# A change to a kernel

A Trainium2 kernel in raw Bass. Each change is traced through the code before it is run; then its result is given, and at the end why.

## The inputs

From the reference program:

~~~python
D_MODEL = 1024
BATCH = 1
SEQ = 128
DEPTH = 2
DEC_BATCH = 1
DEC_SEQ = 256
PAST_LEN = 128
GRID_W = 64
C_CONV = 256
CONV_W = 31
C_FNO = 256
FNO_GROUPS = 4
FNO_GW = C_FNO // FNO_GROUPS
N_HEADS = 8
HEAD_DIM = 64
C_RWKV = N_HEADS * HEAD_DIM
G_RANK = 128
W_RANK = 64
A_RANK = 64
N_DIR = 2
N_BRANCH = 3
D_FF = 2816
N_EXPERTS = 8
TOP_K = 2
D_FF_E = 1408
N_DENSE = (DEPTH + 1) // 2
N_MOE = DEPTH // 2
RMS_EPS = 1e-6
LN_EPS = 1e-5
GN_EPS = 64e-5
OFF_CONV = 0
OFF_FNO = OFF_CONV + 2 * C_CONV
OFF_RWKV = OFF_FNO + C_FNO
N_SHIFT = 3 * C_RWKV + G_RANK + N_DIR * (W_RANK + A_RANK)
OFF_GATE = OFF_RWKV + N_SHIFT
D_IN = OFF_GATE + N_BRANCH * D_MODEL
kernel_name = "hybrid_conv_fnet_rwkv7_diffusion_step"
~~~

The reference program's inputs, by name, type and shape:

~~~text
x_prompt: float32 [1, 128, 1024]
x_sample: float32 [1, 256, 1024]
state_rwkv: float32 [1, 2, 2, 8, 64, 64]
c: float32 [1, 1024]
c_ctx: float32 [1024]
norm1: float32 [2, 1024]
norm2: float32 [2, 1024]
w_ada: float32 [2, 1024, 6144]
b_ada: float32 [2, 6144]
w_in: float32 [2, 1024, 5760]
dw_w: float32 [2, 31, 256]
dw_b: float32 [2, 256]
conv_ln_g: float32 [2, 256]
conv_ln_b: float32 [2, 256]
w_conv_out: float32 [2, 256, 1024]
w_fno_out: float32 [2, 256, 1024]
shift_mu: float32 [2, 1920]
g_up: float32 [2, 128, 512]
dec_w0: float32 [2, 2, 512]
dec_up: float32 [2, 2, 64, 512]
iclr_a0: float32 [2, 2, 512]
iclr_up: float32 [2, 2, 64, 512]
k_k: float32 [2, 512]
k_a: float32 [2, 512]
r_k: float32 [2, 8, 64]
gn_g: float32 [2, 512]
gn_b: float32 [2, 512]
w_rwkv_out: float32 [2, 512, 1024]
w_o: float32 [2, 1024, 1024]
ffn_w_gate: float32 [1, 1024, 2816]
ffn_w_up: float32 [1, 1024, 2816]
ffn_w_down: float32 [1, 2816, 1024]
w_router: float32 [1, 1024, 8]
b_router: float32 [1, 8]
moe_w_gate: float32 [1, 8, 1024, 1408]
moe_w_up: float32 [1, 8, 1024, 1408]
moe_w_down: float32 [1, 8, 1408, 1024]
final_norm: float32 [1024]
~~~

## The kernel

This version passes the check below. Parts that the changes do not touch are left out, as marked.

~~~python
from contextlib import ExitStack
import numpy as np
import concourse.bass as bass
from concourse import mybir
P = 128
DM, DEPTH = 1024, 2
TP, TS = 128, 256
T = TP + TS
SEG = ((0, TP), (TP, T))
KD = DM // P
GRID, CONV_W = 64, 31
CC, CF, CR = 256, 256, 512
# ... lines 13 to 18 left out
LEVELS = 5
NZ = 15
OFF_Z, OFF_G = 768, 2688
DFF, KF = 2816, 22
BRANCHES = (1, 0, 2)
# ... lines 24 to 30 stand in the diff
E_PIECES += [("moe_w_down", k, 1, 0, DM) for k in range(KE - 1)]
E_PIECES += [("moe_w_down", KE - 1, 1, h * DM // 2, DM // 2) for h in range(2)]
NPC = len(E_PIECES)
E_RAW, E_PARTS = NPC // 2, 4
E_AHEAD = E_PARTS - 1
# ... lines 36 to 41 stand in the diff
FILL = 4
F32R = mybir.dt.float32r
I32 = mybir.dt.int32
U32 = mybir.dt.uint32
ALU = mybir.AluOpType
ACT = mybir.ActivationFunctionType
AX = mybir.AxisListType
def tables():
    i = np.arange(P)
    out = {}
    out["ident"] = np.eye(P)
    out["ones"] = np.ones((P, P))
# ... lines 54 to 59 stand in the diff
    c = np.arange(HD)
    ang = 2 * np.pi * (np.outer(c, c) % HD) / HD
    for name, m in (("dft_c", np.cos(ang)), ("dft_s", np.sin(ang))):
        out[name] = np.kron(np.eye(2), m)
    for name, n in (("p", TP), ("s", TS)):
        t = np.arange(n)
        ang = 2 * np.pi * (np.outer(t, t) % n) / n
        scale = 1.0 / np.sqrt(n * HD)
        both = np.stack([np.cos(ang), -np.sin(ang)]) * scale
        out["time_" + name] = both.reshape(2, n // P, P, n).transpose(2, 1, 0, 3).reshape(P, -1)
    s, t = np.arange(C)[:, None], np.arange(C)[None, :]
    both = []
    for strict in (s < t, s > t):
        incl = strict | (s == t)
        both.append(np.concatenate([strict, incl, strict, incl], 1))
    out["pair_mask"] = np.tile(np.concatenate(both, 1), (2, 1))
    lev = []
    for m in range(LEVELS):
        b = 1 << m
        low = (s // (2 * b) == t // (2 * b)) & (s // b > t // b)
        lev += [low, low.T]
    out["level_mask"] = np.tile(np.concatenate(lev, 1), (2, 1))
# ... lines 82 to 88 stand in the diff
        at[k] = (n, v.shape[1])
        n += v.shape[1]
    return at, n
VEC = {
    "A": (("dw_w", 62), ("dw_b", 2), ("conv_ln_g", 2), ("conv_ln_b", 2), ("norm1", 8), ("norm2", 8)),
# ... lines 94 to 97 left out
R_CW, R_RK, R_CNT, R_SL, R_FL, R_PS, R_JL, R_TM = 180, 252, 276, 284, 356, 372, 388, 408
# ... lines 99 to 115 left out
def e_transposes(pe, s, transpose, psum, eprod, i, c):
# ... lines 117 to 120 left out
    for k in range(kn):
        last = transpose(psum[6 + c % 2][:, k * P:(k + 1) * P], eprod[:, (k0 + k) * P:(k0 + k + 1) * P])
# ... lines 123 to 129 left out
def e_rest(eng, s, e_raw, e_w, i, n):
    _, _, kn, _, w = E_PIECES[n % NPC]
    eng.wait_ge(s("e_rounded"), i * NPC + n + 1)
    wr, wl = (p[:, 0:kn * w] for p in e_w[n % E_PARTS])
    eng.tensor_tensor(wl, e_raw[n % E_RAW][:, 0:kn * w], wr.bitcast(F32), ALU.subtract).then_inc(s("e_rest"), 1)
def build(nc, dram, outs, marks):
    yp, ys, new_state = outs
    tcol, ncols = table_columns()
    with ExitStack() as ctx:
# ... lines 139 to 141 left out
        psum = [ctx.enter_context(nc.psum_tensor(f"bank{i}", [P, 512], F32)) for i in range(8)]
        used = {}
        def cut(name, start, n):
            used[name] = (start, start + n)
            assert start + n <= TOTAL, (name, start + n)
            return nc.alloc_sbuf_tensor_at(name, [P, n], F32, offset=base + 4 * start, align_bytes=4)[:, :]
        def parts(name, w, k, *starts):
            return [nc.alloc_sbuf_tensor_at(f"{name}_{part}", [P, k * w], F32R, offset=base + 4 * start, align_bytes=4)[:, :]
                    .rearrange("p (k t) -> p k t", k=k) for part, start in zip(("rounded", "rest"), starts)]
# ... lines 151 to 153 left out
        first = cut("first", o, n_first); o += n_first
# ... lines 155 to 193 left out
        agn1 = cut("agn1", used["BK"][0], NM * T)
# ... lines 195 to 197 left out
        xin = cut("xin", o, 3 * DM).rearrange("p (j d) -> p j d", j=3)
# ... lines 199 to 209 left out
        ada_at = {(l, g): cut(f"ada{l}_{g}", o + 512 * (g - 1) if g else used["adas"][0], 512)
# ... lines 211 to 218 left out
        assert ffn_at + (KF + 6) * T <= used["tok"][0] and used["kk"][1] - used["z"][0] >= KF * T
        ROUTER = TOTAL - 64 - NE
        assert o <= ROUTER, o
        wrt = cut("wrt", ROUTER, 64).rearrange("p (k e) -> p k e", k=KD)
        brt = cut("brt", ROUTER + 64, NE)
        at_ = lambda name: used[name][0]
        merged = [cut(f"merged{k}", at_("Tt") + (4 + k) * T if k < 4 else at_("kk") + (k - 4) * T, T) for k in range(KD)]
        h_parts = {
            "z": parts("h1", T, KD, at_("AR"), at_("BK")),
            "gate": parts("hg", T, KD, at_("AR"), at_("tok")),
            "ffn": parts("h2", T, KD, at_("tok"), at_("vtok")),
            "merged": parts("merged", T, KD, at_("z"), at_("z") + KD * T),
            "prod": parts("prod", T, KF, at_("z"), ffn_at),
        }
        assert at_("z") + 2 * KD * T <= used["cvT"][1]
        NSLOT = 3
        w_parts = [parts(f"weights{i}", P, 4, at_("St") + 1024 * i, at_("St") + 1024 * i + 512) for i in range(NSLOT)]
        branch_parts = [parts("fnp", T, 2, at_("low"), used["cq"][1]), parts("cvp", T, 2, at_("hT"), at_("hT") + 2 * T),
                        parts("yp", T, NM, at_("hT") + 4 * T, at_("Y"))]
        ring_r = [parts(f"ring{i}", 2 * SLOT // 4, 2, at_(f"ring{i}"))[0].rearrange("p a b -> p (a b)") for i in range(RING)]
# ... lines 239 to 253 stand in the diff
        rt_i = rt[:, 560:600].bitcast(I32)
# ... lines 255 to 261 stand in the diff
        BELOW_NORM = min(n for n in range(E_RAW) if used[f"e_raw{n}"][1] > used["sq"][0])
        assert used["e_raw0"][0] >= used["z"][0] + 2 * KD * T
        def tab(name):
            a, n = tcol[name]
            return first[:, a:a + n] if name in FIRST else second[:, a - n_first:a - n_first + n]
        ident, ones, heads, before, iota = (tab(k) for k in ("ident", "ones", "heads", "before", "iota"))
        pair_mask = tab("pair_mask").rearrange("p (d w) -> p d w", d=2)
        level_mask = tab("level_mask").rearrange("p (l w) -> p l w", l=2 * LEVELS)
        time_p = tab("time_p").rearrange("p (j k n) -> p j k n", j=1, k=2)
        time_s = tab("time_s").rearrange("p (j k n) -> p j k n", j=2, k=2)
        eps = {v: tab("eps")[:, i:i + 1] for i, v in enumerate((1e-6, 1e-5, 64e-5))}
# ... lines 273 to 276 left out
                for name, n in VEC[g]:
                    vat[name, l] = (2 * l + gi, r)
                    r += n
        def v(name, l, i=0, n=1):
            g, r = vat[name, l]
# ... lines 282 to 287 stand in the diff
                self.h, self.n = ctx.enter_context(nc.semaphore(name)), 0
        def sem(name):
            if name not in sems:
                sems[name] = Sem(name)
            return sems[name]
        def at(name, *key):
            return sem(name).h, marks.get((name,) + key, 1)
        class Counts:
            def __init__(self, steps):
                self.steps = steps
            def up(self, name, *key, by=1):
                s = sem(name)
                s.n += by
                marks[(name,) + key] = s.n
                if by == 1:
                    self.last = (s.h, s.n)
                return s.h, by
            def step(self):
                return self.up(self.steps)
            def read(self, *job):
                name = f"bank_free{marks.get(('bank',) + job, 0)}"
                self.last = at(name, *job)
                return sem(name).h, 1
# ... lines 311 to 318 left out
        def drained(*job):
            return at(f"bank_free{marks.get(('bank',) + job, 0)}", *job)
# ... lines 321 to 323 left out
        def add(key, src, last):
            blocks.append((key, src, last))
        def halves(key, w, c0, n, last):
            for half in range(2):
                add(key + (half,), cols(w, c0, n, 4 * half), last)
        def add_ada(l, chunks):
            for i in chunks:
                for half in range(2):
                    for j in range(2):
                        add(("ada", l, i, half, j), cols(dram["w_ada"][l], 512 * i + 256 * j, 256, 4 * half), ("ada", l, i, half))
        add_ada(0, range(4))
        for l in range(DEPTH):
# ... lines 336 to 342 left out
            for b in BRANCHES:
                w, k = (("w_conv_out", 2), ("w_fno_out", 2), ("w_rwkv_out", 4))[b]
                for i in range(4):
                    add(("bw", l, b, i, 0), cols(dram[w][l], 256 * i, 256, 0, k), ("br", l, b, 2 * i + 1))
                    halves(("gate", l, b, i), dram["w_in"][l], OFF_G + DM * b + 256 * i, 256, ("gate", l, b, 2 * i + 1))
# ... lines 348 to 395 left out
        def _(sp):
            S = Counts("sync_step")
            for n, (key, (src, k, w), last) in enumerate(blocks):
                if key[0] == "z" and key[2:] == (4, 0):
# ... lines 400 to 402 left out
                    for i, src_ in enumerate((dram["dec_up"][l].rearrange("d r c -> (d r) c"),
                                              dram["iclr_up"][l].rearrange("d r c -> (d r) c"), dram["g_up"][l])):
                        sp.dma_start(low[:, i, :], src_).then_inc(*S.up("low_in", l, by=16))
# ... lines 406 to 414 left out
                sp.dma_start(dst, src).then_inc(*S.up(f"block_in{n % RING}", *key, by=16))
            sp.wait_ge(*at("x_parts", "merged", DEPTH - 1, 3))
            def expert_weights(e, job):
                for n, (name, k0, kn, c0, w) in enumerate(E_PIECES):
                    if job is None and n == BELOW_NORM:
                        sp.wait_ge(*at("h2_ready", DEPTH - 1))
                    if n >= E_RAW and job is None:
                        sp.wait_ge(sem("e_rest").h, n - E_RAW + 1)
                    elif n >= E_RAW:
                        sp.wait_ge(sem("e_rest").h, job * NPC + n - E_RAW + 1)
                    elif job is not None:
                        sp.wait_ge(sem("e_rest").h, (job - 1) * NPC + n - E_RAW + NPC + 1)
                    src = dram[name][0, e].rearrange("(k p) n -> p k n", p=P)[:, k0:k0 + kn, c0:c0 + w]
                    dst = e_raw[n % E_RAW][:, 0:kn * w].rearrange("p (k n) -> p k n", k=kn)
                    sp.dma_start(dst, src).then_inc(sem(e_landed(n)).h, 16)
            expert_weights(0, None)
            sp.wait_ge(*at("jobs_ready"))
# ... lines 432 to 435 left out
            for n in range(E_AHEAD):
                sp.sem_inc(sem(e_landed(n)).h, 16)
            sp.wait_ge(sem("out_stored").h, 16 * 7)
        @block.tensor
        def _(pe):
# ... lines 441 to 456 left out
            def transpose(out, src, n=P):
                return pe.transpose(out, src, ident[0:n, 0:n])
            def mm(out, lhsT, rhs, start, stop):
                return pe.matmul(out, lhsT, rhs, start=start, stop=stop)
# ... lines 461 to 555 left out
            for l in range(DEPTH):
# ... lines 557 to 609 left out
                for m in range(NM):
# ... lines 611 to 614 left out
                    mm(b[:, 0:T], tab("spread")[g, :], ksq[g, 0, :], True, True).then_inc(*E.fill("kkn", l, m))
# ... lines 616 to 863 left out
            s = lambda name: sem(name).h
            pe.sem_inc(s("e_used"), 2)
# ... lines 866 to 870 left out
            def turn_tokens(ks):
                for k in ks:
                    b = begin("htok", k, use=HTOK_BANK[k])
# ... lines 874 to 876 left out
                    last.then_inc(*E.fill("htok", k))
            def h2_pair(g):
                return sem("h2_ready").h, marks.get(("h_even", DEPTH - 1, 1, g), 1)
# ... lines 880 to 886 left out
            for g in range(4):
                pe.wait_ge(*at("h_odd", DEPTH - 1, 1, g))
                pe.wait_ge(*h2_pair(g))
                for k in (2 * g, 2 * g + 1):
                    last = mm(logit[0:NE, 0:T], wrt[:, k, :], hT[:, k, :], k == 0, k == KD - 1)
            last.then_inc(*E.fill("logit"))
            pe.sem_inc(s("e_used"), E_PARTS - 2)
            turn_tokens(range(1))
            b = begin("logit_turned", use=2)
            for j in range(3):
                last = pe.transpose(b[:, j * NE:(j + 1) * NE], lgT[0:NE, j * P:(j + 1) * P], ident[0:NE, 0:NE])
# ... lines 898 to 903 left out
            ch = rt[:, 0:24]
            mm(b[:, 0:24], before, ch, True, False)
            mm(b[:, 8:24], ones, ch[:, 0:16], False, False)
            mm(b[:, 16:24], ones, ch[:, 0:8], False, False)
            for i in range(3):
                last = mm(b[:, 24:32], ones, ch[:, i * NE:(i + 1) * NE], False, i == 2)
# ... lines 910 to 912 left out
            def e_piece(i, n, x, k_out):
                _, k0, kn, _, w = E_PIECES[n]
                pe.wait_ge(s("e_rest"), i * NPC + n + 1)
                wr, wl = e_w[n % E_PARTS]
                for k in range(kn):
                    for c0 in range(0, w, 512):
                        cols_ = slice(k * w + c0, k * w + min(w, c0 + 512))
# ... lines 920 to 924 left out
                last.then_inc(s("e_used"), 1)
            def gather(h, part):
                for j in range(3):
                    last = mm(psum[2 + h][:, :], sel[:, j, :], hT_parts[part][:, j, h * 512:(h + 1) * 512],
# ... lines 929 to 946 stand in the diff
                    pe.wait_ge(s("e_ey"), i * 2 + 2)
                if n_ >= 2:
                    pe.wait_ge(s("e_sc_done"), i * 6 + n_ - 1)
                cols_ = slice(half * 512, (half + 1) * 512)
# ... lines 951 to 954 left out
            pe.wait_ge(s("e_sel"), 1)
            for h in range(2):
                gather(h, 0)
            for k in range(6):
# ... lines 959 to 965 stand in the diff
                pe.wait_ge(s("e_hG"), i * 2 + 2)
                for c in range(3):
                    pe.wait_ge(s("e_prod"), i * 3 + 3 + (1 if c == 2 else 0))
                    if c == 2:
                        slots(i)
                    for n in range(c * CHUNK_PIECES, (c + 1) * CHUNK_PIECES):
                        which = int(E_PIECES[n][0] == "moe_w_up")
# ... lines 973 to 978 stand in the diff
                        e_transposes(pe, s, transpose, psum, eprod, i, c - 1)
                for n in range(3 * CHUNK_PIECES, NPC):
# ... lines 981 to 999 stand in the diff
                    for k in range(4):
                        gate_col = mods[:, DEPTH - 1, 40 + 4 * half + k, t:t + 1].broadcast_to([P, P])
                        last = mm(psum[2 * t + half][:, k * P:(k + 1) * P], gate_col, ident, True, True)
            last.then_inc(*E.up("gate_rows"))
            for n_ in range(6):
                scatter(njobs, n_)
        @block.scalar
        def _(act):
            E = Counts("act_step")
            a = act.activation
            for i, name in enumerate(("c_ctx", "c")):
                act.dma_start(crow[8 * i:8 * i + 8, :], flat(dram[name]).rearrange("(r c) -> r c", c=P))\
                    .then_inc(*E.up("crow_in", by=16))
            act.dma_start(first, dram["tables"][:, 0:n_first]).then_inc(*E.up("first_in", by=16))
            for j in range(3):
                src = dram["x_prompt"][0] if j == 0 else dram["x_sample"][0][(j - 1) * P:j * P, :]
                act.dma_start(xin[:, j, :], src).then_inc(*E.up("x_in", by=16))
            def rows_in(l):
                for g in (2 * l, 2 * l + 1):
                    r = 0
                    for name, n in VEC["AB"[g % 2]]:
                        act.dma_start(rows[r:r + n, g, :], flat(dram[name][l]).rearrange("(r c) -> r c", c=P))\
                            .then_inc(*E.up(f"rows_in{l}", by=16))
                        r += n
            def load_state(l):
                sti = st_in.rearrange("p (h k) -> p h k", h=NH)
                for d in range(2):
                    act.dma_start(sti[64 * d:64 * d + 64, :, :], dram["state_rwkv"][0, l, d].rearrange("h v k -> v h k"))\
                        .then_inc(*E.up("st_in", l, by=16))
            def vectors(l):
                act.wait_ge(*filled("vec", l))
                for g in (2 * l, 2 * l + 1):
                    n = sum(r for _, r in VEC["AB"[g % 2]])
                    ins = a(vec[:, g, 0:n], bank("vec", l)[:, g * P:g * P + n], ACT.Copy)
# ... lines 1034 to 1040 left out
            for k in range(KD):
                act.wait_ge(*filled("xt", k))
                a(xT[:, k, :], bank("xt", k)[:, 0:T], ACT.Copy).then_inc(*E.read("xt", k))
            def ada_copies(l, groups):
                for g in groups:
                    act.wait_ge(*at("block_used", "ada", l, 4 * g + 3, 1))
                    a(ada_at[l, g], psum[4 + g][:, :], ACT.Copy).then_inc(*E.up("ada_copied", l, g))
# ... lines 1048 to 1067 left out
            def convert(n):
# ... lines 1069 to 1076 left out
                a(w_parts[n % NSLOT][0], raw, ACT.Copy).then_inc(*E.up("rounded_ready", *key))
# ... lines 1078 to 1089 left out
            def rounded(phase, l, g, src):
                a(h_parts[phase][0][:, 2 * g:2 * g + 2, :], src, ACT.Copy).then_inc(*E.up("x_rounded", phase, l, g))
            s = lambda name: sem(name).h
            def e_round(i, n0, n1):
                for n in range(n0, n1):
                    _, _, kn, _, w = E_PIECES[n % NPC]
                    act.wait_ge(s("e_used"), i * NPC + n + 1)
                    if n % NPC < E_AHEAD:
                        act.wait_ge(s(e_landed(n % NPC)), i * 16 + 16 * (n // NPC + 1))
                    elif n % E_RAW < E_AHEAD:
                        act.wait_ge(s(e_landed(n)), i * 16 + 16)
                    else:
                        act.wait_ge(s(e_landed(n)), i * (16 * NPC // E_RAW) + 16 * (n // E_RAW + 1))
                    a(e_w[n % E_PARTS][0][:, 0:kn * w], e_raw[n % E_RAW][:, 0:kn * w], ACT.Copy).then_inc(s("e_rounded"), 1)
# ... lines 1104 to 1119 left out
            for l in range(DEPTH):
                squares(l)
                if l == 0:
# ... lines 1123 to 1131 left out
                    act.dma_start(second, dram["tables"][:, n_first:ncols]).then_inc(*E.up("second_in", by=16))
                    act.dma_start(wrt, dram["w_router"][0].rearrange("(k p) e -> p k e", p=P)).then_inc(*E.up("router_in", by=16))
                    act.dma_start(brt, dram["b_router"].broadcast_to([P, NE])).then_inc(*E.up("router_in", by=16))
# ... lines 1135 to 1140 left out
                for m in range(NZ):
                    ahead("z", l, m)
                    act.wait_ge(*filled("z", l, m))
                    a(z[:, m, :], bank("z", l, m)[:, 0:T], ACT.Copy).then_inc(*E.read("z", l, m))
# ... lines 1145 to 1206 left out
                for m in range(2):
                    act.wait_ge(*filled("fno2", l, m))
                    a(fnT[:, m, :], bank("fno2", l, m)[:, 0:T], ACT.Copy).then_inc(*E.read("fno2", l, m))
                exps(0)
                for d in range(2):
                    if d == 1:
                        ada_copies(l, (1, 2))
                    for cp in range(NCP):
                        for i in range(3 if d == 0 else 2):
                            act.wait_ge(*filled("tok", l, d, cp, i))
                            dst = tok[:, i, cp, :] if i < 2 else vtok[:, cp, :]
                            a(dst, bank("tok", l, d, cp, i)[:, :], ACT.Copy).then_inc(*E.read("tok", l, d, cp, i))
# ... lines 1219 to 1224 left out
                    for lev in range(1, LEVELS + 1):
                        for u in range(NCP):
# ... lines 1227 to 1230 left out
                            a(Xs[n % 2], bank("X", l, d, lev, u)[:, :], ACT.Copy).then_inc(*E.read("X", l, d, lev, u))
# ... lines 1232 to 1234 left out
                    for i, step in enumerate(steps(d)):
# ... lines 1236 to 1239 left out
                        a(Wb[i % 2][q, :], bank("W", l, d, i)[q, :], ACT.Copy).then_inc(*E.read("W", l, d, i))
# ... lines 1241 to 1243 left out
                    if d == 0:
                        low_sigmoids(1, 0, range(2, NM))
                        low_sigmoids(1, 1, range(NM))
                        for cp in range(NCP):
# ... lines 1248 to 1250 left out
                            a(Y[:, cp, :], bank("Y", l, d, cp)[:, :], ACT.Copy).then_inc(*E.read("Y", l, d, cp))
# ... lines 1252 to 1256 left out
                    a(so, bank("sf", l, d)[0:64, :], ACT.Copy).then_inc(*E.read("sf", l, d))
                    act.wait_ge(*E.latest())
                    act.dma_start(new_state[0, l, d].rearrange("h v k -> v h k"), so.rearrange("p (h k) -> p h k", h=NH))\
                        .then_inc(*E.up("out_stored", "state", l, d, by=16))
                def branch_rounded(pos, src, g=0):
                    a(branch_parts[pos][0][:, 2 * g:2 * g + 2, :], src, ACT.Copy).then_inc(*E.up("branch_rounded", l, pos, g))
                def branch_convert(pos, m):
# ... lines 1264 to 1268 left out
                    a(high, raw, ACT.Copy).then_inc(*E.up("branch_high", l, pos, m))
# ... lines 1270 to 1276 left out
                for i in range(3 * KD):
# ... lines 1278 to 1317 left out
                    if b_ == 2 and m > 0:
                        act.wait_ge(*at("gated", l, 2, m - 1))
                        a(h_parts["merged"][0][:, m - 1, :], merged[m - 1], ACT.Copy).then_inc(*E.up("m_rounded", l, m - 1))
                act.wait_ge(*at("gated", l, 2, KD - 1))
                a(h_parts["merged"][0][:, KD - 1, :], merged[KD - 1], ACT.Copy).then_inc(*E.up("m_rounded", l, KD - 1))
# ... lines 1323 to 1335 left out
                if l == DEPTH - 1:
                    e_round(0, 0, 1)
                root(l, 1)
                if l == DEPTH - 1:
                    a(stat[:, 95:96], eps[1e-6], ACT.Sigmoid)
                    e_round(0, 1, 2)
                act.wait_ge(*at("modA_ready", l, 1))
                modulate(l, 1)
                if l % 2 == 0:
                    for m in range(KF + 1):
# ... lines 1346 to 1352 left out
                        if m > 0:
                            act.wait_ge(*drained("fu", l, m - 1))
                            a(h_parts["prod"][0][:, m - 1, :], fprod[(m - 1) % 3], ACT.Copy)\
# ... lines 1356 to 1361 left out
            for j in range(2):
                for half in range(2):
                    a(xtok[:, j, half * 512:(half + 1) * 512], bank("xtok", j, half)[:, :], ACT.Copy)\
                        .then_inc(*E.read("xtok", j, half))
            def round_tokens(ks):
                for k in ks:
                    act.wait_ge(*filled("htok", k))
                    flatk = hT_parts[0].rearrange("p j d -> p (j d)")[:, k * 512:(k + 1) * 512]
                    a(flatk, bank("htok", k)[:, :], ACT.Copy).then_inc(*E.up("htok_rounded", k))
            act.wait_ge(*at("out_stored", "state", DEPTH - 1, 1))
            e_round(0, 2, E_AHEAD)
            round_tokens(range(2))
            act.wait_ge(*at("chosen_ready"))
            for i in range(2):
# ... lines 1376 to 1391 stand in the diff
            act.wait_ge(*at("jobs_ready"))
            njobs = act.value_load(rt_i[0:1, 0:1], min_val=NE, max_val=NJOB)
            with act.Fori(0, njobs) as i:
                def e_turn(c):
                    act.wait_ge(s("e_pT_full"), i * 3 + c + 1)
                    src, dst, _ = e_turned(psum, eprodT, c)
                    a(dst, src, ACT.Copy).then_inc(s("e_pT"), 1)
                done = E_AHEAD
                for c, (c0, n) in enumerate(CHUNKS):
                    e_round(i, done, CHUNK_PIECES * (c + 1) + E_PARTS - 1)
                    done = CHUNK_PIECES * (c + 1) + E_PARTS - 1
                    act.wait_ge(s("e_used"), i * NPC + E_PARTS + CHUNK_PIECES * (c + 1))
                    act.wait_ge(s("e_prod"), i * 3 + 3 + c)
                    a(esig[:, 0:n], psum[2 * (c % 2)][:, 0:n], ACT.Sigmoid).then_inc(s("e_sig"), 1)
# ... lines 1406 to 1419 stand in the diff
                for half in range(2):
                    a(ey[0][:, half * 512:(half + 1) * 512], psum[4 + half][:, :], ACT.Copy, scale=wslot).then_inc(s("e_eyr"), 1)
            root_table()
            for j in range(3):
                act.wait_ge(*at("y_sum", j))
                a(htok[:, j, :], yacc[:, j, :], ACT.Square, accum_out=stat[:, 84 + j:85 + j]).then_inc(*E.up("y_squared", j))
                act.wait_ge(*at("y_squared", j))
                a(stat[:, 88 + j:89 + j], stat[:, 84 + j:85 + j], ACT.Sqrt, bias=eps[1e-6], scale=1.0 / DM)\
                    .then_inc(*E.up("y_root", j))
            for j in range(3):
                act.wait_ge(*at("y_ready", j))
                dst = yp[0] if j == 0 else ys[0][(j - 1) * P:j * P, :]
                act.dma_start(dst, yacc[:, j, :]).then_inc(*E.up("out_stored", "y", j, by=16))
        @block.vector
        def _(dve):
            E = Counts("dve_step")
            tt, ts, stt = dve.tensor_tensor, dve.tensor_scalar, dve.scalar_tensor_tensor
            M, A, SUB = ALU.mult, ALU.add, ALU.subtract
# ... lines 1438 to 1446 left out
            def normed(l, which, meanwhile=None):
# ... lines 1448 to 1454 left out
                for g in range(4):
# ... lines 1456 to 1465 left out
                    elif g == 2 and (which == 0 or l % 2 == 0):
                        rest("ffn" if which else "z", l, 1, hT[:, 2:4, :])
            def residual(job, l, gate, which):
                for m in range(KD):
# ... lines 1470 to 1478 left out
                    if job(m)[0] == "fdown":
                        if m < 4:
                            ins.then_inc(sem(f"bank_free{m}").h, 1)
# ... lines 1482 to 1513 left out
            for l in range(DEPTH):
# ... lines 1515 to 1584 left out
                def prep(d):
# ... lines 1586 to 1588 left out
                    for m in range(NM):
                        o_ = slice(m * T, (m + 1) * T)
                        dve.tensor_tensor_scan(tmp4[2][:, o_], tab("reset"), sg[:, o_], 0.0, M, A).then_inc(*E.step())
# ... lines 1592 to 1619 left out
                def later_decay():
                    for m in range(NM):
                        dve.wait_ge(*drained('low', l, 1, 0, m))
                        o_ = slice(m * T, (m + 1) * T)
                        dve.tensor_tensor_scan(cum1[:, o_], tab("reset"), dec1[:, o_], 0.0, M, A).then_inc(*E.step())
# ... lines 1625 to 1839 left out
            def group(a_, n, inner=NE):
                return rt[:, a_:a_ + n * inner].rearrange("p (j e) -> p j e", e=inner)
            lg = rt[:, R_LG:R_LG + 24]
            dve.wait_ge(*filled("logit"))
            dve.tensor_copy(lgT[0:NE, :], bank("logit")[0:NE, 0:T]).then_inc(*E.read("logit"))
            dve.wait_ge(*filled("logit_turned"))
            tt(group(R_LG, 3), bank("logit_turned")[:, 0:24].rearrange("p (j e) -> p j e", e=NE),
               brt.rearrange("p (j e) -> p j e", j=1).broadcast_to([P, 3, NE]), A).then_inc(*E.read("logit_turned"))
            dve.wait_ge(*E.latest())
            for j in range(3):
                dve.max(rt[:, R_MX + 8 * j:R_MX + 8 * j + 8], lg[:, 8 * j:8 * j + 8]).then_inc(*E.step())
            dve.wait_ge(*E.latest())
            mx = group(R_MX, 3)
            tt(rt[:, R_D:R_D + 3], mx[:, :, 0], mx[:, :, 1], SUB).then_inc(*E.step())
            for j in range(3):
                dve.max_index(rt[:, R_IX + 8 * j:R_IX + 8 * j + 8].bitcast(U32), rt[:, R_MX + 8 * j:R_MX + 8 * j + 8],
                                     lg[:, 8 * j:8 * j + 8]).then_inc(*E.step())
            dve.wait_ge(*E.latest())
            dve.tensor_copy(rt[:, R_IF:R_IF + 24], rt[:, R_IX:R_IX + 24].bitcast(U32)).then_inc(*E.step())
            dve.wait_ge(*E.latest())
            code8 = tab("code")[:, 0:NE]
            for i in range(2):
                tt(group(R_OH + 24 * i, 3), code8.rearrange("p (j e) -> p j e", j=1).broadcast_to([P, 3, NE]),
                   group(R_IF, 3)[:, :, i:i + 1].broadcast_to([P, 3, NE]), ALU.is_equal).then_inc(*E.step())
            dve.wait_ge(*E.latest())
            tt(rt[:, 0:24], rt[:, R_OH:R_OH + 24], rt[:, R_OH + 24:R_OH + 48], A).then_inc(*E.up("chosen_ready"))
            def token_rests(ks):
                for k in ks:
                    dve.wait_ge(*at("htok_rounded", k))
                    hi, lo = (p_.rearrange("p j d -> p (j d)")[:, k * 512:(k + 1) * 512] for p_ in hT_parts)
                    tt(lo, bank("htok", k)[:, :], hi.bitcast(F32), SUB).then_inc(*E.read("htok", k))
            token_rests(range(1))
            dve.wait_ge(*filled("rank"))
            rk = rt[:, R_RK:R_RK + 24]
            stt(rk, bank("rank")[:, 0:24], 1.0, rt[:, 0:24], A, M).then_inc(*E.step())
            cnt = rt[:, R_CNT:R_CNT + 8]
            dve.tensor_copy(cnt, bank("rank")[:, 24:32]).then_inc(*E.read("rank"))
            dve.wait_ge(*E.latest())
            by_slot = lambda a_: rt[:, a_:a_ + 72].rearrange("p (j t e) -> p j t e", j=3, t=3)
            for t in range(3):
                ts(by_slot(R_SL)[:, :, t, :], group(R_RK, 3), -1.0 - P * t, None, A).then_inc(*E.step())
            s = lambda name: sem(name).h
            def select_slots(code):
                for j in range(3):
                    ins = ts(sel[:, j, :], iota, rt[:, code(R_SL + 24 * j)], None, ALU.is_equal)
# ... lines 1885 to 1891 stand in the diff
            token_rests(range(1, 6))
            fl = rt[:, R_FL:R_FL + 16]
            for t in range(2):
                ts(fl[:, 8 * t:8 * t + 8], cnt, float(P * (t + 1)), None, ALU.is_gt).then_inc(*E.step())
            dve.wait_ge(*E.latest())
            dve.tensor_tensor_scan(rt[:, R_PS:R_PS + 16], ones[:, 0:16], fl, 0.0, M, A).then_inc(*E.step())
            dve.wait_ge(*E.latest())
            tt(rt[:, R_PS:R_PS + 16], rt[:, R_PS:R_PS + 16], fl, M).then_inc(*E.step())
            jl = rt[:, R_JL:R_JL + 17]
            dve.wait_ge(*E.latest())
            dve.tensor_reduce(jl[:, 0:1], rt[:, R_PS:R_PS + 16], AX.X, ALU.max).then_inc(*E.step())
            dve.wait_ge(*E.latest())
            ts(jl[:, 0:1], jl[:, 0:1], float(NE), None, A).then_inc(*E.step())
            dve.tensor_copy(jl[:, 1:9], code8).then_inc(*E.step())
            extra = group(R_TM, 8, 16)
            tt(extra, rt[:, R_PS:R_PS + 16].rearrange("p (q i) -> p q i", q=1).broadcast_to([P, 8, 16]),
               tab("code")[:, 1:9].rearrange("p (q i) -> p q i", i=1).broadcast_to([P, 8, 16]), ALU.is_equal).then_inc(*E.step())
            dve.wait_ge(*E.latest())
            tt(extra, extra, tab("code")[:, 8:24].rearrange("p (q i) -> p q i", q=1).broadcast_to([P, 8, 16]), M).then_inc(*E.step())
# ... lines 1911 to 1913 left out
            t1 = rt[:, R_TM:R_TM + 17]
            ts(t1, jl, float(NE), -float(NE), ALU.is_ge, M).then_inc(*E.step())
            ts(rt[:, R_TM + 32:R_TM + 49], jl, float(2 * NE), -float(NE), ALU.is_ge, M).then_inc(*E.step())
            dve.wait_ge(*E.latest())
            tt(t1, t1, rt[:, R_TM + 32:R_TM + 49], A).then_inc(*E.step())
# ... lines 1919 to 1921 left out
            dve.tensor_copy(rt_i[:, 1:17], t1[:, 1:17]).then_inc(*E.step())
            dve.tensor_copy(rt_i[:, 0:1], jl[:, 0:1]).then_inc(*E.step())
            dve.tensor_copy(rt_i[:, 17:34], jl).then_inc(*E.up("jobs_ready"))
            dve.wait_ge(*at("zeroed", "yacc"))
            dve.wait_ge(*at("zeroed", "wslot"))
            dve.wait_ge(*at("jobs_ready"))
            dve.sem_inc(s("e_prod"), 3)
            dve.sem_inc(s("e_eyr"), 2)
            njobs = dve.value_load(rt_i[0:1, 0:1], min_val=NE, max_val=NJOB)
# ... lines 1931 to 1940 left out
            def output_rest(i):
                for half in range(2):
                    dve.wait_ge(s("e_eyr"), i * 2 + half + 1)
                    cols_ = slice(half * 512, (half + 1) * 512)
                    stt(ey[1][:, cols_], psum[4 + half][:, :], wslot, ey[0][:, cols_].bitcast(F32), M, SUB).then_inc(s("e_ey"), 1)
            def e_rests(i, n0, n1):
                for n in range(n0, n1):
                    e_rest(dve, s, e_raw, e_w, i, n)
            for i in range(2):
                dve.wait_ge(*at("weights_ready", i))
            for i in range(2):
                oh = group(R_OH + 24 * i, 3)
                tt(oh, oh, group(R_P + 3 * i, 3, 1).broadcast_to([P, 3, NE]), M).then_inc(*E.step())
            dve.wait_ge(*E.latest())
            first_, second_ = (rt[:, R_OH + 24 * i:R_OH + 24 * i + 24].rearrange("p (j t e) -> p j t e", j=3, t=1)
# ... lines 1956 to 1965 stand in the diff
                    src, rounded_, dst = e_turned(psum, eprodT, c)
                    tt(dst, src, rounded_.bitcast(F32), SUB).then_inc(s("e_pT_rest"), 1)
                done = E_AHEAD
                output_rest(i)
                for c, (c0, n) in enumerate(CHUNKS):
                    for n_ in range(3 * c, 3 * c + 3 if c < 2 else 6):
# ... lines 1972 to 1977 stand in the diff
                    tt(esig[:, 0:n], esig[:, 0:n], psum[2 * (c % 2)][:, 0:n], M).then_inc(s("e_silu"), 1)
                    dve.wait_ge(s("e_silu"), i * 3 + c + 1)
# ... lines 1980 to 1990 stand in the diff
                hG_rest(i + 1)
                e_rests(i, GATHERED_AT + E_PARTS, NPC + E_AHEAD)
            output_rest(njobs)
            dve.wait_ge(*at("gate_rows"))
            dve.wait_ge(*at("fin_row_in"))
            dve.wait_ge(*drained("xtok", 2, 1))
            def scaled(j):
                for half in range(2):
                    add_output(njobs, 2 * j + half)
                for half in range(2):
                    y = yacc[:, j, half * 512:(half + 1) * 512]
                    dve.wait_ge(s("e_sc_done"), njobs * 6 + 2 * j + half + 1)
# ... lines 2003 to 2017 left out
        def _(pool):
            E = Counts("pool_step")
            def rests(*kinds, first=0, count=None):
                for n in phase_pieces(*kinds)[first:count]:
# ... lines 2022 to 2025 left out
            def add_square(l, which, k, m):
# ... lines 2027 to 2030 left out
                pool.tensor_tensor(sq[:, k, :], sq[:, k, :], sq[:, m, :], ALU.add).then_inc(*E.up("sq_added", l, which, k))
# ... lines 2032 to 2038 left out
            for l in range(DEPTH):
# ... lines 2040 to 2044 left out
                rests(("z", l), ("cf", l), first=NSLOT)
                pool.wait_ge(*filled("cf", l, 5))
                pool.memset(St, 0.0).then_inc(*E.up("St_zero", l))
                for d in range(2):
                    pool.wait_ge(*filled("pair", l, d, NCP - 1, NH // 2 - 1))
                    for u in range(NCP):
                        pool.tensor_copy(Tt[:, u, :, :], tab("eye64").rearrange("p (a w) -> p a w", a=1).broadcast_to([P, NH, C]))\
# ... lines 2052 to 2058 left out
                for i in range(3 * KD):
                    rests(("gate", l), first=max(2 * i + 2, NSLOT), count=2 * i + 4)
# ... lines 2061 to 2065 left out
                rests(("o", l), first=10, count=13)
                add_square(l, 1, 2, 3)
                rests(("o", l), first=13)
# ... lines 2069 to 2071 left out
                if l % 2 == 0:
                    rests(("fg", l), ("fu", l), ("fd", l), count=NSLOT)
                    x_rests("ffn", l)
                    rests(("fg", l), ("fu", l), ("fd", l), first=NSLOT)
            pool.wait_ge(*filled("o", DEPTH - 1, KD - 1))
            for zero in (ey[0], ey[1], selT):
                pool.memset(zero.bitcast(F32), 0.0).then_inc(*E.step())
            pool.memset(wslot, 0.0).then_inc(*E.up("zeroed", "wslot"))
            e_rest(pool, lambda name: sem(name).h, e_raw, e_w, 0, 0)
# ... lines 2081 to 2086 stand in the diff
        "ffn_w_gate", "ffn_w_up", "ffn_w_down", "w_router", "b_router",
        "moe_w_gate", "moe_w_up", "moe_w_down", "final_norm"]
_OUTS = [(1, TP, DM), (1, TS, DM), (1, DEPTH, 2, NH, HD, HD)]
def kernel(**inputs):
    import concourse.bacc as bacc
    from concourse.bass_utils import run_bass_kernel_spmd as run
    arrays = {n: np.ascontiguousarray(inputs[n]) for n in _INS}
    arrays["tables"] = np.concatenate(list(tables().values()), 1)
    marks = {}
    for _ in range(2):
        nc = bacc.Bacc("TRN2", target_bir_lowering=False, num_devices=1)
        dram = {n: nc.dram_tensor(f"in_{n}", a.shape, F32, kind="ExternalInput").ap() for n, a in arrays.items()}
        outs = [nc.dram_tensor(f"out_{i}", s, F32, kind="ExternalOutput").ap() for i, s in enumerate(_OUTS)]
# ... lines 2100 to 2102 left out
~~~

## The check

Each version is built for the chip and then run in the instruction-level simulator with its race detector on. The run must end, and the outputs must be finite and agree with the reference within bounds. A version can fail by a data race, a semaphore race, a deadlock, NaN or inf, wrong values, a read of memory that it has not written, or a refusal by the build. The simulator fills memory that was never written with NaN and refuses most reads of bytes that still belong to an earlier tile.

## Change 1, to the kernel above

~~~diff
--- before.py
+++ after.py
@@ -24,7 +24,7 @@
 NE, DE, KE = 8, 1408, 11
 CHUNKS = ((0, 512), (512, 512), (1024, 384))
 DOWN = ((0, 4), (4, 4), (8, 3))
-GATHER_AT, GATHERED_AT = 29, 31
+SELECT_AT, SLOTS_AT, ROWS_AT, GATHERED_AT = 20, 20, 27, 31
 HTOK_BANK = (0, 1, 4, 5, 6, 7)
 SCATTER_AT = (3, 5, 7, 9, 11, 13)
 E_PIECES = [(which, 2 * k, 2, c0, n) for c0, n in CHUNKS for which in ("moe_w_gate", "moe_w_up") for k in range(KD // 2)]
@@ -36,6 +36,7 @@
 assert NPC % E_RAW == 0 and NPC % E_PARTS == 0
 CHUNK_PIECES = KD
 NCODE = 3 * NE
+E_RAW_AT = 25640
 NJOB = 16
 DECAY = float(np.exp(-0.5))
 F32 = mybir.dt.float32
@@ -54,6 +55,7 @@
     out["before"] = (i[:, None] < i[None, :]) * 1.0
     out["iota"] = np.tile(np.arange(P), (P, 1))
     out["code"] = np.tile(np.arange(24), (P, 1))
+    out["token"] = i[:, None] + P * np.arange(4)[None, :]
     out["eps"] = np.tile(np.array([1e-6, 1e-5, 64e-5, 0.0]), (P, 1))
     out["heads"] = (i[:, None] // HD == i[None, :] // HD) * 1.0
     out["spread"] = (i[:, None] % 32 == 16 * (i[None, :] // HD)) * 1.0
@@ -82,7 +84,7 @@
     out["eye64"] = np.tile(np.eye(C), (2, 1))
     out["reset"] = np.tile(np.arange(T) % C != 0, (P, 1))
     return {k: np.asarray(v, np.float32) for k, v in out.items()}
-FIRST = ("ident", "ones", "before", "iota", "code", "eps")
+FIRST = ("ident", "ones", "before", "iota", "code", "token", "eps")
 def table_columns():
     at, n = {}, 0
     for k, v in tables().items():
@@ -239,15 +241,17 @@
         wide = [parts(f"wide{i}", P, 4, at_("hT") + 512 * i)[0] for i in range(3)]
         o = low_end
         htok = cut("htok", o, 3 * DM).rearrange("p (j d) -> p j d", j=3)
-        hT_parts = parts("htoken", DM, 3, o, o + 3 * DM); o += 6 * DM
+        hT_parts = parts("htoken", DM, 3, o, o + 3 * DM)
+        hgt = cut("hgt", o, DM); o += 6 * DM
         hG = parts("hG", P, KD, o, o + DM); o += 2 * DM
         eprod = cut("eprod", o, DE); o += DE
-        hgt = cut("hgt", used["eprod"][0], DM)
         ey = [p_[:, 0, :] for p_ in parts("ey", DM, 1, o, o + DM)]; o += 2 * DM
         eprodT = parts("eprodT", P, KE, o, o + DE); o += 2 * DE
         sel, selT = parts("sel", P, 3, o, o + 3 * P); o += 6 * P
-        wsel = cut("wsel", o, 3); o += 3
+        wsel = cut("wsel", o, 6).rearrange("p (j w) -> p j w", w=2); o += 6
         wslot = cut("wslot", o, 1); o += 1
+        wnext = cut("wnext", o, 1); o += 1
+        rows_at = cut("rows_at", o, 1).bitcast(I32); o += 1
         esig = cut("esig", o, 512); o += 512
         lgT = cut("lgT", used["esig"][0], T)
         rt = cut("rt", o, 900); o += 900
@@ -255,7 +259,8 @@
         yacc = cut("yacc", used["hT"][0], 3 * DM).rearrange("p (j d) -> p j d", j=3)
         xtok = cut("xtok", used["xT"][0], 3 * DM).rearrange("p (j d) -> p j d", j=3)
         fin_row = cut("fin_row", o, DM); o += DM
-        o = (o + 7) // 8 * 8
+        assert o <= E_RAW_AT
+        o = E_RAW_AT
         e_raw = [cut(f"e_raw{i}", o + i * DM, DM) for i in range(E_RAW)]; o += E_RAW * DM
         e_w = [[p[:, 0, :] for p in parts(f"e_w{i}", DM, 1, o + 2 * i * DM, o + (2 * i + 1) * DM)] for i in range(E_PARTS)]
         assert o + 2 * E_PARTS * DM <= ROUTER
@@ -282,6 +287,7 @@
             return vec[:, g, r + i:r + i + n]
         def gsig(i):
             return tmp4[3 if i % 8 >= 4 else 0][:, (i % 4) * T:(i % 4 + 1) * T]
+        h_rows = nc.dram_tensor("h_rows", [T, DM], F32, kind="Internal").ap()
         sems = {}
         class Sem:
             def __init__(self, name):
@@ -929,18 +935,22 @@
                               part + j == 0, part == 1 and j == 2)
                 if part == 1:
                     last.then_inc(s("e_gather"), 1)
-            def turn_gathered(i):
+            def turn_gathered(first):
                 for h in range(2):
-                    pe.wait_ge(s("e_hgt"), i * 2 + h + 1)
+                    if first:
+                        pe.wait_ge(s("e_hgt"), h + 1)
                     for k in range(4):
                         last = transpose(psum[h][:, k * P:(k + 1) * P], hgt[:, (4 * h + k) * P:(4 * h + k + 1) * P])
                     last.then_inc(s("e_hT_full"), 1)
             def slots(i):
                 for j in range(3):
-                    transpose(psum[4][:, j * P:(j + 1) * P], sel[:, j, :].bitcast(F32))
+                    last = transpose(psum[4][:, j * P:(j + 1) * P], sel[:, j, :].bitcast(F32))
+                last.then_inc(s("e_selT_full"), 1)
+            def slot_rows(i):
+                pe.wait_ge(s("e_wsel"), i + 1)
                 for j in range(3):
-                    last = mm(psum[5][:, 0:1], sel[:, j, :].bitcast(F32), wsel[:, j:j + 1], j == 0, j == 2)
-                last.then_inc(s("e_selT_full"), 1)
+                    last = mm(psum[5][:, 0:2], sel[:, j, :].bitcast(F32), wsel[:, j, :], j == 0, j == 2)
+                last.then_inc(s("e_slot_full"), 1)
             def scatter(i, n_):
                 j, half = divmod(n_, 2)
                 if n_ == 0:
@@ -959,7 +969,8 @@
                 pe.wait_ge(*drained("htok", k))
             for h in range(2):
                 gather(h, 1)
-            turn_gathered(0)
+            turn_gathered(True)
+            slot_rows(0)
             pe.wait_ge(*at("jobs_ready"))
             njobs = pe.value_load(rt_i[0:1, 0:1], min_val=NE, max_val=NJOB)
             with pe.Fori(0, njobs) as i:
@@ -973,6 +984,8 @@
                         e_piece(i, n, hG, lambda k, c0: (psum[2 * (c % 2) + which], k == 0, k == KD - 1))
                         if n in SCATTER_AT:
                             scatter(i, SCATTER_AT.index(n))
+                        if n == SLOTS_AT:
+                            slot_rows(i + 1)
                     if c == 1:
                         pe.wait_ge(s("e_sc_done"), i * 6 + 6)
                     if c > 0:
@@ -981,19 +994,16 @@
                     k0 = E_PIECES[n][1]
                     if k0 == 0:
                         pe.wait_ge(s("e_selT"), i * 2 + 2)
+                        pe.wait_ge(s("e_rows_at"), i + 2)
                     if k0 == DOWN[1][0]:
                         e_transposes(pe, s, transpose, psum, eprod, i, 2)
                     for c in range(3):
                         if k0 == DOWN[c][0]:
                             pe.wait_ge(s("e_pT_rest"), i * 3 + c + 1)
                     e_piece(i, n, eprodT, lambda k, c0: (psum[4 + (E_PIECES[n][3] + c0) // 512], k == 0, k == KE - 1))
-                    if n == GATHER_AT:
-                        pe.wait_ge(s("e_sel"), i + 2)
-                        for h in range(2):
-                            for part in range(2):
-                                gather(h, part)
-                    elif n == GATHERED_AT:
-                        turn_gathered(i + 1)
+                    if n == GATHERED_AT:
+                        pe.wait_ge(s("e_rows_in"), i * 16 + 16)
+                        turn_gathered(False)
             pe.wait_ge(s("e_hG"), njobs * 2 + 2)
             for t in range(2):
                 for half in range(2):
@@ -1376,16 +1386,16 @@
                 a(rt[:, R_P + 3 * i:R_P + 3 * i + 3], rt[:, R_D:R_D + 3], ACT.Sigmoid, scale=1.0 if i == 0 else -1.0)\
                     .then_inc(*E.up("weights_ready", i))
             round_tokens(range(2, 6))
-            def e_gathered(i):
+            def e_gathered():
                 for h in range(2):
-                    act.wait_ge(s("e_gather"), i * 2 + h + 1)
+                    act.wait_ge(s("e_gather"), h + 1)
                     a(hgt[:, h * 512:(h + 1) * 512], psum[2 + h][:, :], ACT.Copy).then_inc(s("e_hgt"), 1)
             def e_hG_round(i):
                 for h in range(2):
                     act.wait_ge(s("e_hT_full"), i * 2 + h + 1)
                     a(hG[0][:, 4 * h:4 * h + 4, :], psum[h][:, :].rearrange("p (k s) -> p k s", k=4), ACT.Copy)\
                         .then_inc(s("e_hG_rounded"), 1)
-            e_gathered(0)
+            e_gathered()
             act.dma_start(fin_row, dram["final_norm"].rearrange("(o d) -> o d", o=1).broadcast_to([P, DM]))\
                 .then_inc(*E.up("fin_row_in", by=16))
             e_hG_round(0)
@@ -1406,14 +1416,13 @@
                     if c == 1:
                         act.wait_ge(s("e_selT_full"), i + 1)
                         a(selT, psum[4][:, 0:3 * P].rearrange("p (j s) -> p j s", j=3), ACT.Copy).then_inc(s("e_selT"), 1)
-                        a(wslot, psum[5][:, 0:1], ACT.Copy).then_inc(s("e_selT"), 1)
+                        act.wait_ge(s("e_rows_at"), i + 1)
+                        a(wslot, wnext, ACT.Copy).then_inc(s("e_selT"), 1)
                     if c > 0:
                         e_turn(c - 1)
                 e_round(i, done, done + 4)
                 e_turn(2)
-                e_round(i, done + 4, GATHER_AT + E_PARTS)
-                e_gathered(i + 1)
-                e_round(i, GATHER_AT + E_PARTS, GATHERED_AT + E_PARTS)
+                e_round(i, done + 4, GATHERED_AT + E_PARTS)
                 e_hG_round(i + 1)
                 e_round(i, GATHERED_AT + E_PARTS, NPC + E_AHEAD)
                 act.wait_ge(s("e_used"), i * NPC + E_PARTS + NPC)
@@ -1885,7 +1894,7 @@
                 return ins
             def select_weights(code):
                 for j in range(3):
-                    ins = dve.tensor_copy(wsel[:, j:j + 1], rt[:, code(R_CW + 24 * j)])
+                    ins = dve.tensor_copy(wsel[:, j, 0:1], rt[:, code(R_CW + 24 * j)])
                 return ins
             dve.wait_ge(*E.latest())
             select_slots(lambda at_: slice(at_, at_ + 1)).then_inc(s("e_sel"), 1)
@@ -1956,10 +1965,16 @@
                                .broadcast_to([P, 3, 3, NE]) for i in range(2))
             tt(by_slot(R_CW), first_, second_, A).then_inc(*E.step())
             dve.wait_ge(*E.latest())
-            select_weights(lambda at_: slice(at_, at_ + 1))
+            dve.tensor_copy(wsel[:, :, 1], tab("token")[:, 0:3]).then_inc(*E.step())
+            select_weights(lambda at_: slice(at_, at_ + 1)).then_inc(s("e_wsel"), 1)
             hG_rest(0)
             dve.wait_ge(s("e_rest"), 1)
             e_rests(0, 1, E_AHEAD)
+            def slot_values(i):
+                dve.wait_ge(s("e_slot_full"), i + 1)
+                dve.tensor_copy(rows_at, psum[5][:, 1:2])
+                dve.tensor_copy(wnext, psum[5][:, 0:1]).then_inc(s("e_rows_at"), 1)
+            slot_values(0)
             with dve.Fori(0, njobs) as i:
                 def e_turn_rest(c):
                     dve.wait_ge(s("e_pT"), i * 3 + c + 1)
@@ -1972,6 +1987,13 @@
                         e_rests(i, done, SCATTER_AT[n_] + E_AHEAD)
                         done = SCATTER_AT[n_] + E_AHEAD
                         add_output(i, n_)
+                    if c == 2:
+                        e_rests(i, done, SELECT_AT)
+                        dve.wait_ge(s("e_selT_full"), i + 1)
+                        code = dve.value_load(rt_i[0:1, bass.ds(i + 19, 1)], min_val=0, max_val=NCODE - 1)
+                        select_slots(lambda at_: bass.ds(code + at_, 1))
+                        select_weights(lambda at_: bass.ds(code + at_, 1)).then_inc(s("e_wsel"), 1)
+                        done = SELECT_AT
                     e_rests(i, done, CHUNK_PIECES * (c + 1) + E_PARTS - 1)
                     done = CHUNK_PIECES * (c + 1) + E_PARTS - 1
                     dve.wait_ge(s("e_sig"), i * 3 + c + 1)
@@ -1980,11 +2002,8 @@
                     tt(eprod[:, c0:c0 + n], esig[:, 0:n], psum[2 * (c % 2) + 1][:, 0:n], M).then_inc(s("e_prod"), 1)
                     if c > 0:
                         e_turn_rest(c - 1)
-                    if c == 2:
-                        dve.wait_ge(s("e_selT_full"), i + 1)
-                        code = dve.value_load(rt_i[0:1, bass.ds(i + 19, 1)], min_val=0, max_val=NCODE - 1)
-                        select_slots(lambda at_: bass.ds(code + at_, 1))
-                        select_weights(lambda at_: bass.ds(code + at_, 1)).then_inc(s("e_sel"), 1)
+                dve.wait_ge(s("e_selT"), i * 2 + 2)
+                slot_values(i + 1)
                 e_rests(i, done, done + 4)
                 e_turn_rest(2)
                 e_rests(i, done + 4, GATHERED_AT + E_PARTS)
@@ -2081,6 +2100,23 @@
             for k in range(6):
                 pool.wait_ge(*filled("htok", k))
             pool.memset(yacc, 0.0).then_inc(*E.up("zeroed", "yacc"))
+            for k in range(6):
+                pool.wait_ge(*drained("htok", k))
+            for j in range(3):
+                pool.tensor_tensor(htok[:, j, :], hT_parts[0][:, j, :].bitcast(F32), hT_parts[1][:, j, :].bitcast(F32), ALU.add)\
+                    .then_inc(*E.up("row_summed"))
+                pool.wait_ge(*at("row_summed"))
+                pool.dma_start(h_rows[j * P:(j + 1) * P, :], htok[:, j, :]).then_inc(*E.up("rows_stored", by=16))
+            s = lambda name: sem(name).h
+            pool.wait_ge(*at("rows_stored"))
+            pool.wait_ge(s("e_gather"), 2)
+            pool.wait_ge(*at("jobs_ready"))
+            njobs = pool.value_load(rt_i[0:1, 0:1], min_val=NE, max_val=NJOB)
+            with pool.Fori(0, njobs) as i:
+                pool.wait_ge(s("e_rows_at"), i + 2)
+                pool.wait_ge(s("e_hT_full"), i * 2 + 2)
+                pool.indirect_dma_start(hgt, None, h_rows, bass.IndirectOffsetOnAxis(rows_at, 0))\
+                    .then_inc(s("e_rows_in"), 16)
 _INS = ["x_prompt", "x_sample", "state_rwkv", "c", "c_ctx", "norm1", "norm2", "w_ada", "b_ada", "w_in",
         "dw_w", "dw_b", "conv_ln_g", "conv_ln_b", "w_conv_out", "w_fno_out", "shift_mu", "g_up",
         "dec_w0", "dec_up", "iclr_a0", "iclr_up", "k_k", "k_a", "r_k", "gn_g", "gn_b", "w_rwkv_out", "w_o",
~~~

### Trace

1. The diff, in order.
- Constants: `GATHER_AT` goes; `SELECT_AT = SLOTS_AT = 20` and `ROWS_AT = 27` come in; `GATHERED_AT` stays 31. `E_RAW_AT = 25640`.
- Tables: `token`, [128, 4], is added to `FIRST`.
- SBUF: `hgt` moves from `eprod` to the start of `hT_parts`. `wsel` becomes [P, 3, 2], and `wnext` and `rows_at` (int32) are new.
- DRAM: `h_rows`, [384, 1024].
- PE: `turn_gathered(first)`, `slots` (bank 4), new `slot_rows` (bank 5). In-loop gathers into banks 2 and 3 go; a wait on `e_rows_in` replaces them.
- ACT: `e_gathered` runs only once; `wslot` comes from `wnext`.
- DVE: selection moves to piece 20; `slot_values` reads bank 5.
- Pool: sums the token parts into `htok`, stores them to `h_rows`, then runs one indirect DMA into `hgt` per job.

2. Placement of `hgt`. `hT_parts = parts("htoken", DM, 3, o, o + 3 * DM)`, then `hgt = cut("hgt", o, DM)`, then `o += 6 * DM`. Part 0 covers words o to o+3071 and part 1 covers o+3072 to o+6143. `hgt` covers o to o+1023, which is exactly `hT_parts[0][:, 0, :]`. Every reader of that row must finish before `hgt` is written.

3. PE as reader. Both `gather(h, 0)` calls, which read part 0, are issued before `gather(h, 1)`, which reads part 1. `e_gather` is raised only on the last matmul of `gather(h, 1)`. The Trainium skill's tensor-engine page says matmuls start and complete in program order, so `e_gather >= 1` covers all part 0 reads, including those of h=1. ACT's first `hgt` write is safe against PE.

4. DVE as reader. `token_rests` reads `hi` in part 0 and signals through `E.read("htok", k)`. PE executes `pe.wait_ge(*drained("htok", k))` for k = 0..5 before `gather(h, 1)`, so ACT's wait on `e_gather` covers these reads too.

5. Pool as reader, which is new. Pool waits `drained("htok", k)` for six k, then reads `hT_parts[0][:, 0, :]` and `hT_parts[1][:, 0, :]` into `htok[:, 0, :]`. What holds ACT's write back until this read is done? ACT's `e_gathered` is:
`act.wait_ge(s("e_gather"), h + 1)` followed by `a(hgt[:, h * 512:(h + 1) * 512], psum[2 + h][:, :], ACT.Copy)`.
PE raises `e_gather` after the same six drains and its own matmuls, with no wait on Pool's sum. The read is signalled by `row_summed`, a new name. Its only wait is `pool.wait_ge(*at("row_summed"))`. `rows_stored` is likewise waited on only by Pool.

6. Could an older Pool signal cover it? `zeroed` for `yacc` and `wslot`, and the `e_rest` of piece 0, are all issued before the sum, so they prove nothing about it. Pool's wait `pool.wait_ge(s("e_gather"), 2)` stands after the sums and orders only the later indirect DMA after PE's gathers. The edge needed runs from Pool's j=0 sum to ACT's write, and no line gives it.
After the drains, two chains run freely: Pool's 1024-column two-input add, and PE's six short matmuls followed by ACT's copy. ACT's h=0 write reaches columns 0..511 and its h=1 write reaches 512..1023, both inside Pool's read. If ACT wins, `h_rows` rows 0..127 also hold gathered values plus token rests. This is an unordered read and write of one SBUF region, met before the job loop.

7. The indirect DMA into `hgt`. For i=0 it waits for `e_rows_at >= 2` and `e_hT_full >= 2`. The latter is PE's second turn of the initial `hgt`. For i=1 it waits for 3 and 4. PE waits for `e_rows_in >= 16`, then 32, before turning. Pool's full `rows_stored` count is 48, so the DRAM reads follow landed stores. This chain closes.

8. `rows_at` and `wnext`. `slot_values(i + 1)` waits `e_slot_full >= i + 2`. PE issues `slot_rows(i + 1)` in job i, after its job i-1 wait on `e_rows_in`, so the old DMA has finished with `rows_at`. ACT copies `wnext` to `wslot` and raises `e_selT`; DVE waits `i * 2 + 2` before replacing `wnext`. Both close.

9. `sel`, `wsel` and bank 5. DVE reselects after `e_selT_full >= i + 1`, raised after PE's earlier `slot_rows(i)`. PE's next `slot_rows(i + 1)` waits for `e_wsel >= i + 2`. `slot_values(0)` precedes that second increment, so bank 5 is read before it is rewritten. Down pieces wait for `e_rows_at >= i + 2` at k0 = 0 before they write bank 5. The initial bank 5 token block is covered by the `htok` drains.

10. Deadlock around piece 20. In chunk 2 DVE's scatter range is empty, with `done` = 19. It makes rest 19, waits for `e_selT_full`, selects, then makes rests 20..26. PE raises `e_selT_full` before piece 16 and needs rest 20 only for piece 20, so no cycle appears. ACT's c=1 wait on `e_rows_at >= i + 1` is met by the previous job's `slot_values`, or by `slot_values(0)`.

11. Values. An fp32 one-hot product with token numbers up to 383 gives integer rows. An empty slot gives row 0 and weight 0, so its gathered token contributes nothing. `hgt`, `h_rows` and the offset column are legal operands: the gather is issued from GpSimd, as the Trainium skill's DMA page requires for indirect transfers, and none of its operands is in PSUM. Net named growth in this part is five words plus four table columns. The base of `o` is not printed, so the `E_RAW_AT` total cannot be formed.

12. Weighing. Steps 7 to 10 close, and no build fault is visible. Steps 5 and 6 leave a missing edge on every schedule: Pool's read of `hT_parts[0][:, 0, :]` against ACT's write of `hgt` in the same bytes. A race detector should meet this before the first job, ahead of any final comparison. The forecast is a data race.

Verdict before the run: it fails with a data race (chance of passing: 5 in 100).

### Result

The version failed with a data race.

~~~text
RaceCondition: Single-core race (core 0)
WRITE(htok_164) without proper synchronization with prior op READ(htoken_rounded_165) which is PE instruction #9465, but this WRITE is only synchronized with PE instructions through #9460.
Prior Instruction I-12061 :  PE Matmult wait:S[e_sel]>=1 out=[dt.float32@bank2_set:[[512, 128], [1, 512]]] in=[dt.float32r@htoken_rounded_165_set:[[3072, 128], [1, 512]], dt.float32r@sel_rounded_175_set:[[384, 128], [1, 128]]] start_tensor_calc=True stop_tensor_calc=False tile_size=(128, 128) tile_position=(0, 0) 
Current Instruction I-18319 :  PL TensorTensor wait:S[bank_free7]>=10 out=[dt.float32@htok_164_set:[[3072, 128], [1, 1024]]] in=[dt.float32@htoken_rounded_165_set:[[3072, 128], [1, 1024]], dt.float32@htoken_rest_166_set:[[3072, 128], [1, 1024]]] op=AluOpType.add  update:S[row_summed]++1
~~~

## Trying a fix

The message names Pool's add into `htok_164` (I-18319) against PE's part 0 gather (I-12061, PE #9465); Pool knows PE only through #9460. `htok` and part 0 of `hT_parts` both start at `o`, so the new sum writes in place over rows that `gather(h, 0)` reads. Pool waits only for the `htok` drains, which do not cover the gathers; its `e_gather` wait stands after the sums. That wait must come first. The same overlap extends step 5: `hgt` is also `htok[:, 0, :]`, so ACT's `e_gathered` must follow both Pool's sum and the store that reads that row. The full `rows_stored` count supplies both edges without splitting the count of three DMAs or finding new space for `hgt`.

~~~diff
--- before.py
+++ after.py
@@ -1388,4 +1388,5 @@
             round_tokens(range(2, 6))
             def e_gathered():
+                act.wait_ge(*at("rows_stored"))
                 for h in range(2):
                     act.wait_ge(s("e_gather"), h + 1)
@@ -2103,4 +2104,5 @@
             for k in range(6):
                 pool.wait_ge(*drained("htok", k))
+            pool.wait_ge(sem("e_gather").h, 2)
             for j in range(3):
                 pool.tensor_tensor(htok[:, j, :], hT_parts[0][:, j, :].bitcast(F32), hT_parts[1][:, j, :].bitcast(F32), ALU.add)\
@@ -2110,5 +2112,4 @@
             s = lambda name: sem(name).h
             pool.wait_ge(*at("rows_stored"))
-            pool.wait_ge(s("e_gather"), 2)
             pool.wait_ge(*at("jobs_ready"))
             njobs = pool.value_load(rt_i[0:1, 0:1], min_val=NE, max_val=NJOB)
~~~

PE finishes all gathers, then Pool sums and stores, and only after 48 increments does ACT write `hgt`. PE's gathers wait for neither Pool's sum nor ACT's copy, so the new chain has no cycle. The ACT wait takes its count from the first build pass, where the last mark is 48. No space or semaphore is added. The remaining risk is a second fault in the job loop, in the indirect DMA or the slot values, which this run never reached. Chance of passing: 72 in 100.

The patched version passed the check.

The pass confirms that the three hunks together end the reported race; no run tested the ACT wait alone, and the version was not run on a chip. They cure the fault and give up two overlaps: Pool's sums with the gathers, and ACT's first copy with the stores. By the printed placement, a first copy into `eprod` would need no store wait. "Pool waits only for the `htok` drains" is false: it also waits `filled("htok", k)`, which covers no gather.

## Why change 1 failed

The rule is that a write must follow every read that needs the old contents of the same bytes, whatever name the reader uses. Both `e_gather` increments come from `gather(h, 1)`, issued after the part 0 matmuls, and matmuls complete in program order (step 3).

The rule comes from the code and the message; the skill's architecture page calls unsynchronised concurrent access to the same memory a real hazard. A chip could therefore gather from a part 0 that already holds the sum (not run); that error may be small. In the kernel before the change, no printed Pool line writes `htok` or part 0 between ACT's rounding of the tokens and the gathers.

The trace in hindsight. Step 6 reached the outcome by a different cause: Pool's read against ACT's `hgt` write. By the code that race is also real, but the message does not report it, and no run tested it alone; the patched version orders the pair with ACT's wait on `rows_stored`. Step 5 wrote "into `htok[:, 0, :]`" and never placed `htok`, though step 2 had part 0 at o to o+3071, the same words. Step 12 is false at "A race detector should meet this before the first job, ahead of any final comparison", if "this" is the ACT pair: the reported pair is PE's part 0 read and Pool's `htok` write. Step 6 noted that Pool's `e_gather` wait stands after the sums, which is the gap behind the reported race, but it asked only for another edge, from the j=0 sum to ACT's write. The failing result settled none of steps 7 to 10; the patched version's pass, which keeps the job loop as it was, agrees with them.

To carry over. When a change adds a writer to an old buffer name, work out that name's address range and order the write after every read, through any alias and on any engine, that needs the old contents.
